# A change to a kernel

A Trainium2 kernel in raw Bass. Each change is traced through the code before it is run; then its result is given, and at the end why.

## The inputs

From the reference program:

~~~python
D_MODEL = 1024
BATCH = 1
SEQ = 512
DEPTH = 2
N_MIXERS = 2
ROPE_THETA = 500000.0
RMS_EPS = 1e-6
Q_BLOCK = 128
MLA_HEADS = 16
MLA_NOPE = 128
MLA_ROPE = 64
MLA_V = 128
MLA_QK = MLA_NOPE + MLA_ROPE
MLA_Q_LORA = 384
MLA_KV_LORA = 256
MLA_IN = MLA_Q_LORA + MLA_KV_LORA + MLA_ROPE + MLA_HEADS * MLA_V
NSA_HEADS = 16
NSA_GROUPS = 4
NSA_HPG = NSA_HEADS // NSA_GROUPS
NSA_DK = 96
NSA_DV = 64
NSA_ROT = NSA_DK // 4
CMP_LEN = 32
CMP_STRIDE = 16
SEL_LEN = 64
N_SELECT = 16
WINDOW = 512
NSA_Q_BLOCK = 64
SEL_FORCE = 1e4
NSA_SIZES = (NSA_HEADS * NSA_DK,
             NSA_GROUPS * NSA_DK, NSA_GROUPS * NSA_DV,
             NSA_GROUPS * NSA_DK, NSA_GROUPS * NSA_DV,
             NSA_GROUPS * NSA_DK, NSA_GROUPS * NSA_DV,
             3 * NSA_HEADS, NSA_HEADS * NSA_DV)
NSA_IN = sum(NSA_SIZES)
kernel_name = "hybrid_mla_nsa_gated_trunk"
_drawn_inputs = setup_inputs
def setup_inputs(seed: int = 0) -> dict:
    key = jax.random.key(seed)
    k = jax.random.split(key, 24)
    n_mla = (DEPTH + N_MIXERS - 1) // N_MIXERS
    n_nsa = (DEPTH + N_MIXERS - 2) // N_MIXERS
    def dense(kk, shape):
        return jax.random.normal(kk, shape, jnp.float32) * shape[-2] ** -0.5
    def gain(kk, shape):
        return 1.0 + 0.05 * jax.random.normal(kk, shape, jnp.float32)
    x = jax.random.normal(k[0], (BATCH, SEQ, D_MODEL), jnp.float32)
    offsets = jax.random.randint(k[1], (BATCH, 1), 0, 1024, dtype=jnp.int32)
    positions = offsets + jnp.arange(SEQ, dtype=jnp.int32)[None, :]
    return {
        "x": x,
        "positions": positions,
        "norm_g": gain(k[2], (DEPTH, D_MODEL)),
        "mla_w_in": dense(k[3], (n_mla, D_MODEL, MLA_IN)),
        "mla_g_cq": gain(k[4], (n_mla, MLA_Q_LORA)),
        "mla_w_uq": dense(k[5], (n_mla, MLA_Q_LORA, MLA_HEADS * MLA_QK)),
        "mla_g_ckv": gain(k[6], (n_mla, MLA_KV_LORA)),
        "mla_w_ukv": dense(k[7], (n_mla, MLA_KV_LORA, MLA_HEADS * (MLA_NOPE + MLA_V))),
        "mla_g_q": gain(k[8], (n_mla, MLA_QK)),
        "mla_g_k": gain(k[9], (n_mla, MLA_QK)),
        "mla_w_out": dense(k[10], (n_mla, MLA_HEADS * MLA_V, D_MODEL)),
        "nsa_w_in": dense(k[11], (n_nsa, D_MODEL, NSA_IN)),
        "nsa_g_q": gain(k[12], (n_nsa, NSA_DK)),
        "nsa_g_k": gain(k[13], (n_nsa, 3, NSA_DK)),
        "nsa_pe_k": 0.02 * jax.random.normal(k[14], (n_nsa, CMP_LEN, NSA_DK), jnp.float32),
        "nsa_w1_k": dense(k[15], (n_nsa, CMP_LEN * NSA_DK, NSA_DK)),
        "nsa_w2_k": dense(k[16], (n_nsa, NSA_DK, NSA_DK)),
        "nsa_pe_v": 0.02 * jax.random.normal(k[17], (n_nsa, CMP_LEN, NSA_DV), jnp.float32),
        "nsa_w1_v": dense(k[18], (n_nsa, CMP_LEN * NSA_DV, NSA_DV)),
        "nsa_w2_v": dense(k[19], (n_nsa, NSA_DV, NSA_DV)),
        "nsa_w_out": dense(k[20], (n_nsa, NSA_HEADS * NSA_DV, D_MODEL)),
    }
def setup_inputs(seed=0):
    import zlib
    import numpy as np
    out = dict(_drawn_inputs(seed))
    spreads = {}
    factors = {'norm_g': 3.798,
     'mla_g_cq': 8.0,
     'mla_g_ckv': 7.961,
     'mla_g_q': 8.0,
     'mla_g_k': 8.0,
     'nsa_g_q': 8.0,
     'nsa_g_k': 8.0,
     'nsa_pe_k': 8.0,
     'nsa_pe_v': 64.0}
    for name, (base, spread) in spreads.items():
        noise = np.random.default_rng([zlib.crc32(name.encode()), seed]).standard_normal(out[name].shape)
        drawn = base * np.exp(spread * noise) if base else spread * noise
        out[name] = __import__('jax').numpy.asarray(drawn.astype(out[name].dtype))
    for name, factor in factors.items():
        out[name] = (out[name] * factor).astype(out[name].dtype)
    return out
~~~

## The kernel

This version passes the check below. Parts that the changes do not touch are left out, as marked.

~~~python
from contextlib import ExitStack
import numpy as np
import concourse.bass as bass
from concourse import mybir
F32 = mybir.dt.float32
F32R = mybir.dt.float32r
BF16 = mybir.dt.bfloat16
I32 = mybir.dt.int32
ACT = mybir.ActivationFunctionType
ALU = mybir.AluOpType
AX = mybir.AxisListType
P = 128
SEQ, DM = 512, 1024
NT = SEQ // P
# ... lines 15 to 17 left out
FLOOR = -1e20
H = 16
NOPE, ROPE, DV0 = 128, 64, 128
QK = NOPE + ROPE
HQK = QK // 2
# ... lines 23 to 27 left out
WQ, WKV = QK, NOPE + DV0
G, HPG, DK, DV = 4, 4, 96, 64
# ... lines 30 to 32 left out
NCMP = (SEQ - LCMP) // STRIDE + 1
NC = 32
QW = H * DK
# ... lines 36 to 39 left out
FREQS = HALF0 + HALF1
# ... lines 41 to 49 left out
        self.eng, self.sem, self.n, self.base = eng, sem, 0, 0
    def link(self, ins):
        ins.then_inc(self.sem, 1)
        self.n += 1
        self.eng.wait_ge(self.sem, self.base + self.n)
    def enter(self, i, steps):
        self.start, self.steps = self.base + self.n, steps
        self.base, self.n = self.start + i * steps, 0
    def leave(self, trips):
        assert self.n == self.steps, (self.n, self.steps)
        self.base, self.n = self.start + trips * self.steps, 0
def mm3(nc, out, a, b, start, stop):
    nc.tensor.matmul(out, a[0], b[0], start=start, stop=False)
    nc.tensor.matmul(out, a[0], b[1], start=False, stop=False)
    return nc.tensor.matmul(out, a[1], b[0], start=False, stop=stop)
def trunk(nc, x, positions, inv_freq, norm_g, mla_w_in, mla_g_cq, mla_w_uq, mla_g_ckv, mla_w_ukv,
          mla_g_q, mla_g_k, mla_w_out, nsa_w_in, nsa_g_q, nsa_g_k, nsa_pe_k, nsa_w1_k, nsa_w2_k,
          nsa_pe_v, nsa_w1_v, nsa_w2_v, nsa_w_out, out):
    with ExitStack() as whole:
        names = set()
        def sem(name):
            assert name not in names
            names.add(name)
            return whole.enter_context(nc.semaphore(name))
        def sb(ctx, name, shape, dt=F32):
            return ctx.enter_context(nc.sbuf_tensor(name, shape, dt))
        keep = lambda name, shape, dt=F32: sb(whole, name, shape, dt)
        whole.enter_context(nc.allow_non_contiguous_dma(reason="gains and positions are short"))
        bank = [whole.enter_context(nc.psum_tensor(f"bank{b}", [P, 512], F32)) for b in range(8)]
        x_sb = keep("x_sb", [P, NT, DM])
        ident = keep("ident", [P, P])
        identb = keep("identb", [P, P], BF16)
        causal = keep("causal", [P, P], BF16)
        cmask = keep("cmask", [P, NT, NC])
# ... lines 84 to 263 left out
        def transpose_block(ctx, tag, src, kt, gain, dst_hi, dst_lo, norm=None, before=None):
# ... lines 265 to 338 left out
        with ExitStack() as layer:
# ... lines 340 to 392 left out
            with ExitStack() as ctx:
# ... lines 394 to 404 left out
                prob = sb(ctx, "prob", [P, 2, SEQ])
                probT = sb(ctx, "probT", [P, 2, SEQ])
                negmax = sb(ctx, "negmax", [P, 2, NT])
# ... lines 408 to 415 left out
                x_done, x_hi = sem("x_done"), sem("x_hi")
                s_done, max_done, exp_done = sem("s_done"), sem("max_done"), sem("exp_done")
                t_done, pt_ready, pv_done, o_free = sem("t_done"), sem("pt_ready"), sem("pv_done"), sem("o_free")
# ... lines 419 to 422 left out
                def positive(v):
# ... lines 424 to 438 left out
                def heads(eng, step):
                    with eng.Fori(0, H - 4, 2) as h:
                        step(h, 0, True, True)
                        step(h + 1, 1, True, True)
                    for h in range(H - 4, H):
                        step(h, h % 2, h + 1 < H, h + 2 < H)
                @block.tensor
                def _(pe):
                    def project(n, a, t):
# ... lines 448 to 451 left out
                        tok = slice(t * P, (t + 1) * P)
# ... lines 453 to 455 left out
                        for k in range(KKV):
                            last = mm3(nc, p_bank[t % 2][:, WQ:WQ + WKV],
# ... lines 458 to 460 left out
                    def turn(n, t):
# ... lines 462 to 465 left out
                        for part in range(4):
                            src = (qn, kn)[part // 2][:, t, (part % 2) * HQK:(part % 2 + 1) * HQK]
                            last = nc.tensor.transpose(x_bank[t % 2][0:HQK, part * P:(part + 1) * P], src, ident[:, :])
                        last.then_inc(x_done, 1)
                    def scores(h, a, i):
                        if i == 0:
                            pe.wait_ge(x_free, 4 * h + 4)
                        tok, keys = slice(i * P, (i + 1) * P), (i + 1) * P
                        dst = score_bank[i % 2]
                        for part in range(2):
                            mm3(nc, dst[:, 0:keys], (qkT_hi[a][:, part, tok], qkT_lo[a][:, part, tok]),
                                (qkT_hi[a][:, 2 + part, 0:keys], qkT_lo[a][:, 2 + part, 0:keys]),
                                start=part == 0, stop=False)
                        nc.tensor.matmul(dst[:, tok], identb[:, :], causal[:, :], start=False,
                                         stop=True).then_inc(s_done, 1)
                    def turn_probs(h, i):
                        pe.wait_ge(exp_done, 4 * h + i + 1)
                        if i == NT - 1:
                            pe.wait_ge(pt_ready, 4 * h + i)
                        for j in range(i + 1):
                            last = nc.tensor.transpose(pt_bank[:, j * P:(j + 1) * P],
                                                       prob[:, i % 2, j * P:(j + 1) * P], ident[:, :])
                        last.then_inc(t_done, 1)
                    def values(h, i):
                        pe.wait_ge(pt_ready, 4 * h + i + 1)
                        pe.wait_ge(o_free, 4 * h + i + 1)
                        for j in range(i + 1):
                            last = nc.tensor.matmul(o_bank[:, 0:DV0], probT[:, i % 2, j * P:(j + 1) * P],
                                                    v_all[:, j, bass.ds(h * DV0, DV0)],
                                                    start=j == 0, stop=j == i)
                        last.then_inc(pv_done, 1)
                    def step(h, a, x, p):
                        for i in range(NT):
                            scores(h, a, i)
                            if x:
                                turn(h + 1, i)
                            if i >= 2:
                                values(h, i - 2)
                            if i >= 1:
                                turn_probs(h, i - 1)
                            if p:
                                project(h + 2, a, i)
                        turn_probs(h, 3)
                        values(h, 2)
                        values(h, 3)
# ... lines 511 to 517 left out
                def _(act):
# ... lines 519 to 523 left out
                    def stats(n, t):
# ... lines 525 to 528 left out
                        nc.scalar.activation(sq_junk[:, 0:QK], src[:, 0:QK], ACT.Square, scale=float(QK) ** -0.5,
                                             accum_out=ms[:, t, 0:1])
# ... lines 531 to 534 left out
                    def high(n, a, t):
                        act.wait_ge(x_done, 4 * n + t + 1)
                        nc.scalar.activation(qkT_hi[a][:, :, t * P:(t + 1) * P],
                                             x_bank[t % 2][0:HQK, :].rearrange("p (a t) -> p a t", a=4),
                                             ACT.Copy).then_inc(x_hi, 1)
                    def exponential(h, a, i):
                        act.wait_ge(max_done, 4 * h + i + 1)
                        keys = (i + 1) * P
                        nc.scalar.activation(prob[:, i % 2, 0:keys], score_bank[i % 2][:, 0:keys], ACT.Exp,
                                             bias=negmax[:, a, i:i + 1], accum_out=rowsum[:, a, i:i + 1]
                                             ).then_inc(exp_done, 1)
# ... lines 546 to 549 left out
                    def step(h, a, x, p):
                        for i in range(NT):
                            exponential(h, a, i)
                            if x:
                                high(h + 1, 1 - a, i)
                            if i == 0 and (not isinstance(h, int) or h + 3 < H):
                                split_weights(h + 3, 1 - a)
                            if i >= 2:
                                probs_out(h, i - 1)
                            if p:
                                stats(h + 2, i)
# ... lines 561 to 600 left out
                def _(dve):
# ... lines 602 to 615 left out
                    def low(n, a, t):
                        dve.wait_ge(x_hi, 4 * n + t + 1)
                        at = slice(t * P, (t + 1) * P)
                        nc.vector.tensor_tensor(qkT_lo[a][:, :, at],
                                                x_bank[t % 2][0:HQK, :].rearrange("p (a t) -> p a t", a=4),
                                                qkT_hi[a][:, :, at].bitcast(F32), ALU.subtract).then_inc(x_free, 1)
                    def maximum(h, a, i):
                        dve.wait_ge(s_done, 4 * h + i + 1)
                        nc.vector.tensor_reduce(negmax[:, a, i:i + 1], score_bank[i % 2][:, 0:(i + 1) * P], AX.X,
                                                ALU.max, negate=True).then_inc(max_done, 1)
                    def probs_out(h, i):
                        dve.wait_ge(t_done, 4 * h + i + 1)
                        nc.vector.tensor_copy(probT[:, i % 2, 0:(i + 1) * P],
                                              pt_bank[:, 0:(i + 1) * P]).then_inc(pt_ready, 1)
                    def gate(h, a, i):
                        o.link(nc.vector.reciprocal(rinv[:, i:i + 1], rowsum[:, a, i:i + 1]))
                        dve.wait_ge(pv_done, 4 * h + i + 1)
                        at = z_sb[:, i, bass.ds(h * DV0, DV0)]
                        nc.vector.scalar_tensor_tensor(at, o_bank[:, 0:DV0], rinv[:, i:i + 1], at, ALU.mult,
                                                       ALU.mult).then_inc(o_free, 1)
                    def step(h, a, x, p):
                        for i in range(NT):
                            maximum(h, a, i)
                            if x:
                                low(h + 1, 1 - a, i)
                            if i == 0 and (not isinstance(h, int) or h + 3 < H):
                                split_weights(h + 3, 1 - a)
                            if i == 1:
                                probs_out(h, 0)
                            if i >= 2:
                                gate(h, a, i - 2)
                            if p and i >= 1:
                                scale(h + 2, i - 1)
                        probs_out(h, 3)
                        gate(h, a, 2)
                        if p:
                            scale(h + 2, 3)
                        gate(h, a, 3)
# ... lines 654 to 663 left out
                    with dve.Fori(0, H - 4, 2) as h:
                        o.base, o.n = h * NT, 0
                        step(h, 0, True, True)
                        step(h + 1, 1, True, True)
                    o.base, o.n = (H - 4) * NT, 0
                    for h in range(H - 4, H):
                        step(h, h % 2, h + 1 < H, h + 2 < H)
            with ExitStack() as ph:
                o_hi = sb(ph, "o_hi", [P, ZZ // P, SEQ], F32R)
                o_lo = sb(ph, "o_lo", [P, ZZ // P, SEQ], F32R)
                with ExitStack() as ctx:
                    transpose_block(ctx, "o0", z_sb, ZZ // P, None, o_hi, o_lo)
                with ExitStack() as ctx:
                    def evacuate(what, t, c0, width, acc):
                        at = x_sb[:, t, bass.ds(c0, width)]
                        return nc.vector.tensor_tensor(at, acc, at, ALU.add)
                    run_stream(ctx, [(mla_w_out[0], 0, CW, DM // CW, "x")], o_hi, o_lo, evacuate, "dve")
# ... lines 681 to 687 stand in the diff
                h_hi = sb(ph, "h1_hi", [P, DM // P, SEQ], F32R)
                h_lo = sb(ph, "h1_lo", [P, DM // P, SEQ], F32R)
                with ExitStack() as ctx:
                    transpose_block(ctx, "x1", x_sb, DM // P, g_x[:, 1, :], h_hi, h_lo, norm=[(0, DM)])
                with ExitStack() as ctx:
                    def evacuate(what, t, c0, width, acc):
                        dst = {"q": qs, "kv": kv, "g": gates, "z": z_sb}[what]
                        return nc.vector.tensor_copy(dst[:, t, bass.ds(c0, width)], acc)
                    w = nsa_w_in[0]
                    run_stream(ctx, [(w, 0, CW, QW // CW, "q"), (w, QW, G * DK, KVW // (G * DK), "kv"),
                                     (w, QW + KVW, GW, 1, "g"), (w, QW + KVW + GW, CW, Z1 // CW, "z")],
                               h_hi, h_lo, evacuate, "dve")
            kT_hi = sb(mixer, "kT_hi", [DK, 2, G, SEQ], F32R)
            kT_lo = sb(mixer, "kT_lo", [DK, 2, G, SEQ], F32R)
            kcT_hi = sb(mixer, "kcT_hi", [DK, G, NC], F32R)
            kcT_lo = sb(mixer, "kcT_lo", [DK, G, NC], F32R)
            v_diag = sb(mixer, "v_diag", [P, G, NT, DV])
            with ExitStack() as ctx:
# ... lines 706 to 718 left out
                loaded1, dve_s, mean_ready, factor1 = sem("loaded1"), sem("dve_o1"), sem("mean_ready1"), sem("factor1")
                normed_b, turned1, copied1 = sem("normed1"), sem("turned1"), sem("copied1")
                hi1, silu1, gate1, pool_s, spread = sem("hi1"), sem("silu1"), sem("gate1"), sem("pool_o1"), sem("spread1")
# ... lines 722 to 729 left out
                def norm_rotate(dve, o, view, heads, gain, t, rows, number):
# ... lines 731 to 733 left out
                    nc.vector.tensor_reduce(mean[0:rows, 0:heads], s, AX.X, ALU.add).then_inc(mean_ready, 1)
# ... lines 735 to 761 left out
                def _(pe):
                    for g in range(G):
                        for t in range(NT):
                            last = nc.tensor.transpose(bank[g][0:DK, t * P:(t + 1) * P],
                                                       kv[:, t, KC + g * DK:KC + (g + 1) * DK], ident[:, :])
                        last.then_inc(turned1, 1)
                    for g in range(G):
                        for t in range(NT):
                            last = nc.tensor.transpose(bank[4 + g][0:DV, t * P:(t + 1) * P],
# ... lines 771 to 775 left out
                    nc.tensor.transpose(bank[0][0:DV, LCMP:2 * LCMP], pev[:, :],
                                        ident[0:LCMP, 0:LCMP]).then_inc(turned1, 1)
                    pe.wait_ge(copied1, 9)
                    for w1, srcT, peT, bb, bh, d in ((w1k, kcT, pekT, 1, 2, DK), (w1v, vcT, pevT, 3, 4, DV)):
# ... lines 780 to 782 left out
                        for l in range(LCMP):
                            rhs = srcT[:, :, l:l + (NCMP - 1) * STRIDE + 1:STRIDE]
                            last = nc.tensor.matmul(bank[bh][0:d, 0:G * NCMP].rearrange("p (g n) -> p g n", g=G),
                                                    w1[:, l, :], rhs, start=l == 0, stop=l == LCMP - 1)
                        last.then_inc(turned1, 1)
                    pe.wait_ge(silu1, 2)
                    for g in range(G):
                        last = nc.tensor.matmul(bank[5][0:NC, g * DK:(g + 1) * DK], hidk[:, g, :], w2k[:, :],
                                                start=True, stop=True)
                    last.then_inc(turned1, 1)
                    for g in range(G):
                        last = nc.tensor.matmul(bank[6][0:NC, g * DV:(g + 1) * DV], hidv[:, g, :], w2v[:, :],
                                                start=True, stop=True)
                    last.then_inc(turned1, 1)
                    pe.wait_ge(normed_b, 1)
                    for g in range(G):
                        last = nc.tensor.transpose(bank[7][0:DK, g * NC:(g + 1) * NC], kcmp[:, g, :],
                                                   ident[0:NC, 0:NC])
                    last.then_inc(turned1, 1)
                    pe.wait_ge(normed_b, 1 + len(work))
                    for b, c0 in enumerate((KS, KW)):
                        for g in range(G):
# ... lines 805 to 808 left out
                            for t in range(NT):
                                last = nc.tensor.transpose(bank[u % 4][0:DK, t * P:(t + 1) * P],
                                                           kv[:, t, c0 + g * DK:c0 + (g + 1) * DK], ident[:, :])
                            last.then_inc(turned1, 1)
                @block.scalar
                def _(act):
                    nc.scalar.activation(gates[:, :, :], gates[:, :, :], ACT.Sigmoid)
# ... lines 816 to 818 left out
                    act.wait_ge(copied1, 11)
                    nc.scalar.activation(hidk[:, :, 0:NCMP], bank[2][0:DK, 0:G * NCMP].rearrange("p (g n) -> p g n", g=G),
                                         ACT.Silu, bias=biask[:, 0:1]).then_inc(silu1, 1)
                    nc.scalar.activation(hidv[:, :, 0:NCMP], bank[4][0:DV, 0:G * NCMP].rearrange("p (g n) -> p g n", g=G),
                                         ACT.Silu, bias=biasv[:, 0:1]).then_inc(silu1, 1)
                    act.wait_ge(turned1, 14)
                    nc.scalar.activation(kcT_hi[:, :, :], bank[7][0:DK, 0:G * NC].rearrange("p (g n) -> p g n", g=G),
                                         ACT.Copy).then_inc(hi1, 1)
                    for u in range(2 * G):
                        act.wait_ge(turned1, 15 + u)
                        nc.scalar.activation(kT_hi[:, u // G, u % G, :], bank[u % 4][0:DK, :],
                                             ACT.Copy).then_inc(hi1, 1)
                @block.gpsimd
                def _(pool):
# ... lines 833 to 840 stand in the diff
                        o.link(nc.gpsimd.tensor_scalar(m, m, 1.0 / DK, EPS, ALU.mult, ALU.add))
                        nc.gpsimd.tensor_tensor(m, m, minus_half[0:rows, 0:heads], ALU.pow).then_inc(factor1, 1)
                @block.vector
                def _(dve):
                    o = Order(dve, dve_s)
                    for g in range(G):
                        dve.wait_ge(turned1, g + 1)
                        nc.vector.tensor_copy(kcT[:, g, :], bank[g][0:DK, :]).then_inc(copied1, 1)
                    for g in range(G):
                        dve.wait_ge(turned1, G + g + 1)
                        nc.vector.tensor_copy(vcT[:, g, :], bank[4 + g][0:DV, :]).then_inc(copied1, 1)
                    dve.wait_ge(turned1, 9)
                    nc.vector.tensor_copy(pekT[:, :], bank[0][0:DK, 0:LCMP])
                    nc.vector.tensor_copy(pevT[:, :], bank[0][0:DV, LCMP:2 * LCMP]).then_inc(copied1, 1)
                    dve.wait_ge(turned1, 11)
                    dve.wait_ge(spread, 1)
                    nc.vector.tensor_copy(biask[:, :], bank[1][0:DK, 0:1]).then_inc(copied1, 1)
                    nc.vector.tensor_copy(biasv[:, :], bank[3][0:DV, 0:1]).then_inc(copied1, 1)
                    dve.wait_ge(turned1, 13)
                    nc.vector.tensor_copy(vcmp[:, :, :], bank[6][0:NC, 0:G * DV].rearrange("p (g d) -> p g d", g=G)
                                          ).then_inc(spread, 1)
                    o.link(nc.vector.tensor_copy(kcmp[:, :, :],
                                                 bank[5][0:NC, 0:G * DK].rearrange("p (g d) -> p g d", g=G)))
                    norm_rotate(dve, o, kcmp[:, :, :], G, gk1[:, 0, :], NT, NC, 1)
                    dve.wait_ge(hi1, 1)
                    nc.vector.tensor_tensor(kcT_lo[:, :, :], bank[7][0:DK, 0:G * NC].rearrange("p (g n) -> p g n", g=G),
                                            kcT_hi[:, :, :].bitcast(F32), ALU.subtract).then_inc(copied1, 1)
                    for number, (view, heads, gain, t) in enumerate(work):
                        norm_rotate(dve, o, view(), heads, gain, t, P, number + 2)
                    for u in range(2 * G):
                        dve.wait_ge(hi1, 2 + u)
                        nc.vector.tensor_tensor(kT_lo[:, u // G, u % G, :], bank[u % 4][0:DK, :],
                                                kT_hi[:, u // G, u % G, :].bitcast(F32),
                                                ALU.subtract).then_inc(copied1, 1)
# ... lines 875 to 886 stand in the diff
                c_eT = sb(ctx, "c_eT", [P, P])
                c_max = sb(ctx, "c_max", [P, NT])
                c_sum = sb(ctx, "c_sum", [P, NT])
# ... lines 890 to 1071 stand in the diff
                o_lo = sb(ph, "o1_lo", [P, Z1 // P, SEQ], F32R)
                with ExitStack() as ctx:
                    transpose_block(ctx, "o1", z_sb, Z1 // P, None, o_hi, o_lo)
                with ExitStack() as ctx:
                    def evacuate(what, t, c0, width, acc):
                        at = x_sb[:, t, bass.ds(c0, width)]
                        return nc.vector.tensor_tensor(at, acc, at, ALU.add)
                    run_stream(ctx, [(nsa_w_out[0], 0, CW, DM // CW, "x")], o_hi, o_lo, evacuate, "dve")
                with ExitStack() as ctx:
                    stored = sem("stored")
                    block = ctx.enter_context(nc.Block())
                    @block.sync
                    def _(sp):
                        for t in range(NT):
                            sp.dma_start(out[0, t * P:(t + 1) * P, :], x_sb[:, t, :]).then_inc(stored, 16)
# ... lines 1087 to 1105 left out
~~~

## The check

Each version is built for the chip and then run in the instruction-level simulator with its race detector on. The run must end, and the outputs must be finite and agree with the reference within bounds. A version can fail by a data race, a semaphore race, a deadlock, NaN or inf, wrong values, a read of memory that it has not written, or a refusal by the build. The simulator fills memory that was never written with NaN and refuses most reads of bytes that still belong to an earlier tile.

## Change 1, to the kernel above

~~~diff
--- before.py
+++ after.py
@@ -681,7 +681,7 @@
         with ExitStack() as layer:
             z_sb = sb(layer, "z1_sb", [P, NT, Z1])
             mixer = ExitStack()
-            qs = sb(mixer, "qs", [P, NT, QW + DK])
+            qs = sb(mixer, "qs", [P, NT, QW])
             kv = sb(mixer, "kv", [P, NT, KVW])
             gates = sb(mixer, "gates", [P, NT, GW])
             with ExitStack() as ph:
@@ -833,8 +833,7 @@
                     o = Order(pool, pool_s)
                     nc.gpsimd.memset(hidk[:, :, :], 0.0)
                     nc.gpsimd.memset(hidv[:, :, :], 0.0)
-                    nc.gpsimd.memset(v_diag[:, :, :, :], 0.0)
-                    nc.gpsimd.memset(qs[:, :, QW:QW + DK], 0.0).then_inc(spread, 1)
+                    nc.gpsimd.memset(v_diag[:, :, :, :], 0.0).then_inc(spread, 1)
                     for number, (rows, heads) in enumerate([(NC, G)] + [(P, w[1]) for w in work]):
                         pool.wait_ge(mean_ready, number + 1)
                         m = mean[0:rows, 0:heads]
@@ -875,12 +874,12 @@
             with ExitStack() as ctx:
                 U = 2 * NT
                 q_stage = sb(ctx, "q_stage", [P, NT, DK])
-                qT_hi = sb(ctx, "qT_hi", [DK, SEQ], F32R)
-                qT_lo = sb(ctx, "qT_lo", [DK, SEQ], F32R)
+                qT_hi = [sb(ctx, f"qT_hi{a}", [DK, SEQ], F32R) for a in range(2)]
+                qT_lo = [sb(ctx, f"qT_lo{a}", [DK, SEQ], F32R) for a in range(2)]
                 prob = sb(ctx, "prob1", [P, 3, SEQ])
                 probT = sb(ctx, "probT1", [P, 2, SEQ])
-                negmax = sb(ctx, "negmax1", [P, U])
-                sums = sb(ctx, "sums1", [P, U])
+                negmax = sb(ctx, "negmax1", [P, 2, U])
+                sums = sb(ctx, "sums1", [P, 2, U])
                 coef = sb(ctx, "coef1", [P, U])
                 c_s = sb(ctx, "c_s", [P, NT, NC])
                 c_e = sb(ctx, "c_e", [P, NT, NC])
@@ -890,182 +889,232 @@
                 c_coef = sb(ctx, "c_coef", [P, NT])
                 o_sw = sb(ctx, "o_sw", [P, NT, 2, DV])
                 o_c = sb(ctx, "o_c", [P, NT, DV])
-                score_bank, pt_bank, o_bank, c_bank, x_bank = bank[0:3], bank[3:5], bank[5], bank[6], bank[7]
-                x_done, x_hi, q_ready = sem("x_done1"), sem("x_hi1"), sem("q_ready1")
+                score_bank, pt_bank, o_bank, c_bank = bank[0:3], bank[3:5], bank[5:7], bank[7]
+                x_done, x_hi, q_ready, q_staged = sem("x_done1"), sem("x_hi1"), sem("q_ready1"), sem("q_staged")
                 s_done, max_done, exp_done = sem("s_done1"), sem("max_done1"), sem("exp_done1")
                 t_done, pt_ready, pv_done = sem("t_done1"), sem("pt_ready1"), sem("pv_done1")
-                pt_ready_act = sem("pt_ready_act1")
-                c_done, c_shift, c_exp, ct_done, ct_ready, cv_done = (sem(n) for n in (
-                    "c_done", "c_shift", "c_exp", "ct_done", "ct_ready", "cv_done"))
+                pt_ready_act, coef_done = sem("pt_ready_act1"), sem("coef_done")
+                c_done, c_left, c_shift, c_exp, ct_done, ct_ready, cv_done, cv_left = (sem(n) for n in (
+                    "c_done", "c_left", "c_shift", "c_exp", "ct_done", "ct_ready", "cv_done", "cv_left"))
                 o_left, mixed, dve_s, pool_s = sem("o_left"), sem("mixed"), sem("dve_o2"), sem("pool_o2")
-                coef_done, q_staged = sem("coef_done"), sem("q_staged")
                 block = ctx.enter_context(nc.Block())
-                positive = lambda v: not isinstance(v, int) or v > 0
-                by_act = (1, 2, 5, 6)
+                by_act = (1, 3, 5, 6, 7)
                 n_act, n_dve = len(by_act), U - len(by_act)
+                keys_of = lambda u: (u // 2 + 1) * P
+                def heads(eng, step):
+                    step(0, 0, False, True)
+                    step(1, 1, True, True)
+                    with eng.Fori(1, H // 2 - 1) as pair:
+                        step(2 * pair, 0, True, True)
+                        step(2 * pair + 1, 1, True, True)
+                    step(H - 2, 0, True, True)
+                    step(H - 1, 1, True, False)
                 @block.tensor
                 def _(pe):
                     def turn_q(n):
                         pe.wait_ge(q_staged, n + 1)
                         for t in range(NT):
-                            last = nc.tensor.transpose(x_bank[0:DK, t * P:(t + 1) * P],
+                            last = nc.tensor.transpose(c_bank[0:DK, t * P:(t + 1) * P],
                                                        q_stage[:, t, :], ident[:, :])
                         last.then_inc(x_done, 1)
-                    def scores(h, g, u):
+                    def scores(h, a, u):
                         i, b = u // 2, u % 2
                         tok, keys = slice(i * P, (i + 1) * P), (i + 1) * P
                         dst = score_bank[u % 3]
-                        mm3(nc, dst[:, 0:keys], (qT_hi[:, tok], qT_lo[:, tok]),
-                            (kT_hi[:, b, g, 0:keys], kT_lo[:, b, g, 0:keys]), start=True, stop=False)
+                        mm3(nc, dst[:, 0:keys], (qT_hi[a][:, tok], qT_lo[a][:, tok]),
+                            (kT_hi[:, b, h // HPG, 0:keys], kT_lo[:, b, h // HPG, 0:keys]), start=True, stop=False)
                         nc.tensor.matmul(dst[:, tok], identb[:, :], causal[:, :], start=False,
                                          stop=True).then_inc(s_done, 1)
+                    def compressed_scores(h, a):
+                        for i in range(NT):
+                            tok = slice(i * P, (i + 1) * P)
+                            last = mm3(nc, c_bank[:, i * NC:(i + 1) * NC], (qT_hi[a][:, tok], qT_lo[a][:, tok]),
+                                       (kcT_hi[:, h // HPG, :], kcT_lo[:, h // HPG, :]), start=True, stop=True)
+                        last.then_inc(c_done, 1)
                     def turn_probs(h, u):
                         pe.wait_ge(exp_done, U * h + u + 1)
-                        i = u // 2
-                        for j in range(i + 1):
+                        for j in range(u // 2 + 1):
                             last = nc.tensor.transpose(pt_bank[u % 2][:, j * P:(j + 1) * P],
                                                        prob[:, u % 3, j * P:(j + 1) * P], ident[:, :])
                         last.then_inc(t_done, 1)
-                    def values(h, g, u):
+                    def values(h, a, u):
                         i, b = u // 2, u % 2
                         if u in by_act:
                             pe.wait_ge(pt_ready_act, n_act * h + by_act.index(u) + 1)
                         else:
-                            pe.wait_ge(pt_ready, n_dve * h + u + 1 - sum(a < u for a in by_act))
-                        if u == 0:
-                            pe.wait_ge(o_left, h + 1)
+                            pe.wait_ge(pt_ready, n_dve * h + u + 1 - sum(v < u for v in by_act))
+                        if u == 0 and (not isinstance(h, int) or h >= 2):
+                            pe.wait_ge(o_left, h - 1)
                         for j in range(i + 1):
                             c0 = (VS, VW)[b]
-                            last = nc.tensor.matmul(o_bank[:, u * DV:(u + 1) * DV], probT[:, u % 2, j * P:(j + 1) * P],
-                                                    kv[:, j, bass.ds(c0 + g * DV, DV)], start=j == 0, stop=j == i)
+                            last = nc.tensor.matmul(o_bank[a][:, u * DV:(u + 1) * DV],
+                                                    probT[:, u % 2, j * P:(j + 1) * P],
+                                                    kv[:, j, bass.ds(c0 + (h // HPG) * DV, DV)],
+                                                    start=j == 0, stop=j == i)
                         last.then_inc(pv_done, 1)
+                    def step(h, a, prev, nxt):
+                        for k in range(U):
+                            if k < U - 2:
+                                scores(h, a, k + 2)
+                            turn_probs(h, k)
+                            if k == 1 and nxt:
+                                pe.wait_ge(c_left, h + 1)
+                                turn_q(h + 1)
+                            if k == 3:
+                                if nxt:
+                                    pe.wait_ge(q_ready, h + 2)
+                                pe.wait_ge(c_exp, h + 1)
+                                nc.tensor.transpose(c_bank[:, 0:P], c_e[:, :, :].rearrange("p i n -> p (i n)"),
+                                                    ident[:, :]).then_inc(ct_done, 1)
+                            if k == 5:
+                                pe.wait_ge(ct_ready, h + 1)
+                                nc.tensor.matmul(c_bank[:, 0:NT * DV], c_eT[:, :],
+                                                 v_diag[:, h // HPG, :, :].rearrange("p i d -> p (i d)"),
+                                                 start=True, stop=True).then_inc(cv_done, 1)
+                            if k:
+                                values(h, a, k - 1)
+                            elif prev:
+                                values(h - 1, 1 - a, U - 1)
+                            if k == U - 1 and nxt:
+                                pe.wait_ge(cv_left, h + 1)
+                                compressed_scores(h + 1, 1 - a)
+                            if k >= U - 2 and nxt:
+                                scores(h + 1, 1 - a, k + 2 - U)
                     turn_q(0)
-                    with pe.Fori(0, G) as g:
-                        with pe.Fori(0, HPG) as hh:
-                            h = g * HPG + hh
-                            pe.wait_ge(q_ready, h + 1)
-                            pe.wait_ge(o_left, h + 1)
-                            for i in range(NT):
-                                tok = slice(i * P, (i + 1) * P)
-                                last = mm3(nc, c_bank[:, i * NC:(i + 1) * NC], (qT_hi[:, tok], qT_lo[:, tok]),
-                                           (kcT_hi[:, g, :], kcT_lo[:, g, :]), start=True, stop=True)
-                            last.then_inc(c_done, 1)
-                            for u in range(U + 3):
-                                if u < U:
-                                    scores(h, g, u)
-                                if u == U:
-                                    turn_q(h + 1)
-                                if 2 <= u < U + 2:
-                                    turn_probs(h, u - 2)
-                                if u >= 3:
-                                    values(h, g, u - 3)
-                                if u == 4:
-                                    pe.wait_ge(c_exp, h + 1)
-                                    nc.tensor.transpose(c_bank[:, 0:P], c_e[:, :, :].rearrange("p i n -> p (i n)"),
-                                                        ident[:, :]).then_inc(ct_done, 1)
-                                if u == 6:
-                                    pe.wait_ge(ct_ready, h + 1)
-                                    nc.tensor.matmul(c_bank[:, 0:NT * DV], c_eT[:, :],
-                                                     v_diag[:, g, :, :].rearrange("p i d -> p (i d)"),
-                                                     start=True, stop=True).then_inc(cv_done, 1)
+                    pe.wait_ge(q_ready, 1)
+                    compressed_scores(0, 0)
+                    scores(0, 0, 0)
+                    scores(0, 0, 1)
+                    heads(pe, step)
+                    values(H - 1, 1, U - 1)
                 @block.scalar
                 def _(act):
-                    def high(n):
+                    def high(n, a):
                         act.wait_ge(x_done, n + 1)
-                        nc.scalar.activation(qT_hi[:, :], x_bank[0:DK, :], ACT.Copy).then_inc(x_hi, 1)
-                    high(0)
-                    with act.Fori(0, H) as h:
-                        for u in range(U + 2):
-                            if u < U:
-                                act.wait_ge(max_done, U * h + u + 1)
-                                keys = (u // 2 + 1) * P
-                                nc.scalar.activation(prob[:, u % 3, 0:keys], score_bank[u % 3][:, 0:keys], ACT.Exp,
-                                                     bias=negmax[:, u:u + 1], accum_out=sums[:, u:u + 1]
-                                                     ).then_inc(exp_done, 1)
-                            if u == 1:
+                        nc.scalar.activation(qT_hi[a][:, :], c_bank[0:DK, :], ACT.Copy).then_inc(x_hi, 1)
+                    def exponential(h, a, u):
+                        act.wait_ge(max_done, U * h + u + 1)
+                        nc.scalar.activation(prob[:, u % 3, 0:keys_of(u)], score_bank[u % 3][:, 0:keys_of(u)],
+                                             ACT.Exp, bias=negmax[:, a, u:u + 1], accum_out=sums[:, a, u:u + 1]
+                                             ).then_inc(exp_done, 1)
+                    def step(h, a, prev, nxt):
+                        for k in range(U):
+                            if k < U - 2:
+                                exponential(h, a, k + 2)
+                            if k in by_act:
+                                act.wait_ge(t_done, U * h + k + 1)
+                                nc.scalar.activation(probT[:, k % 2, 0:keys_of(k)], pt_bank[k % 2][:, 0:keys_of(k)],
+                                                     ACT.Copy).then_inc(pt_ready_act, 1)
+                            if k == 1:
+                                if nxt:
+                                    high(h + 1, 1 - a)
                                 act.wait_ge(c_shift, h + 1)
                                 nc.scalar.activation(c_e[:, :, :], c_s[:, :, :], ACT.Exp).then_inc(c_exp, 1)
-                            if u - 2 in by_act:
-                                if u - 2 == by_act[-1]:
-                                    high(h + 1)
-                                act.wait_ge(t_done, U * h + u - 2 + 1)
-                                keys = ((u - 2) // 2 + 1) * P
-                                nc.scalar.activation(probT[:, (u - 2) % 2, 0:keys], pt_bank[(u - 2) % 2][:, 0:keys],
-                                                     ACT.Copy).then_inc(pt_ready_act, 1)
+                            if k >= U - 2 and nxt:
+                                exponential(h + 1, 1 - a, k + 2 - U)
+                    high(0, 0)
+                    exponential(0, 0, 0)
+                    exponential(0, 0, 1)
+                    heads(act, step)
                 @block.gpsimd
                 def _(pool):
                     o = Order(pool, pool_s)
                     def stage(n):
                         nc.gpsimd.tensor_copy(q_stage[:, :, :], qs[:, :, bass.ds(n * DK, DK)]).then_inc(q_staged, 1)
-                    stage(0)
-                    nc.gpsimd.memset(o_c[:, :, :], 0.0).then_inc(mixed, 1)
-                    with pool.Fori(0, H) as h:
-                        o.enter(h, 2)
-                        pool.wait_ge(x_done, h + 1)
-                        stage(h + 1)
-                        pool.wait_ge(o_left, h + 2)
+                    def mix(h):
+                        pool.wait_ge(o_left, h + 1)
                         o.link(nc.gpsimd.tensor_tensor(o_c[:, :, :], o_c[:, :, :], o_sw[:, :, 0, :], ALU.add))
                         o.link(nc.gpsimd.tensor_tensor(o_c[:, :, :], o_c[:, :, :], o_sw[:, :, 1, :], ALU.add))
                         at = z_sb[:, :, bass.ds(h * DV, DV)]
                         nc.gpsimd.tensor_tensor(at, o_c[:, :, :], at, ALU.mult).then_inc(mixed, 1)
-                        o.leave(H)
+                    def step(h, a, prev, nxt):
+                        if not isinstance(h, int) or h + 2 < H:
+                            pool.wait_ge(x_done, h + 2)
+                            stage(h + 2)
+                        if prev:
+                            o.base, o.n = 2 * (h - 1), 0
+                            mix(h - 1)
+                    stage(0)
+                    pool.wait_ge(x_done, 1)
+                    stage(1)
+                    heads(pool, step)
+                    mix(H - 1)
                 @block.vector
                 def _(dve):
                     o = Order(dve, dve_s)
-                    def low(n):
+                    def low(n, a):
                         dve.wait_ge(x_hi, n + 1)
-                        nc.vector.tensor_tensor(qT_lo[:, :], x_bank[0:DK, :], qT_hi[:, :].bitcast(F32),
+                        nc.vector.tensor_tensor(qT_lo[a][:, :], c_bank[0:DK, :], qT_hi[a][:, :].bitcast(F32),
                                                 ALU.subtract).then_inc(q_ready, 1)
-                    nc.vector.memset(coef[:, :], 0.0).then_inc(o_left, 1)
-                    dve.wait_ge(o_left, 1)
-                    low(0)
-                    with dve.Fori(0, H) as h:
-                        o.enter(h, 7)
-                        gate = gates[:, :, bass.ds(h * 3, 3)]
-                        dve.wait_ge(c_done, h + 1)
-                        o.link(nc.vector.tensor_tensor(c_s[:, :, :], c_bank[:, 0:NT * NC].rearrange("p (i n) -> p i n", n=NC),
-                                                       cmask[:, :, :], ALU.add))
-                        o.link(nc.vector.tensor_reduce(c_max[:, :], c_s[:, :, :], AX.X, ALU.max))
-                        o.link(nc.vector.tensor_scalar(c_max[:, :], c_max[:, :], FLOOR, None, ALU.max))
-                        nc.vector.tensor_tensor(c_s[:, :, :], c_s[:, :, :],
-                                                c_max[:, :].unsqueeze(2).to_broadcast([P, NT, NC]),
-                                                ALU.subtract).then_inc(c_shift, 1)
-                        for u in range(U + 2):
-                            if u < U:
-                                dve.wait_ge(s_done, U * h + u + 1)
-                                nc.vector.tensor_reduce(negmax[:, u:u + 1], score_bank[u % 3][:, 0:(u // 2 + 1) * P],
-                                                        AX.X, ALU.max, negate=True).then_inc(max_done, 1)
-                            if u == 3:
+                    def maximum(h, a, u):
+                        dve.wait_ge(s_done, U * h + u + 1)
+                        nc.vector.tensor_reduce(negmax[:, a, u:u + 1], score_bank[u % 3][:, 0:keys_of(u)],
+                                                AX.X, ALU.max, negate=True).then_inc(max_done, 1)
+                    def leave(h, a):
+                        o.link(nc.vector.reciprocal(coef[:, :], sums[:, a, :]))
+                        two = coef[:, :].rearrange("p (i b) -> p i b", b=2)
+                        nc.vector.tensor_tensor(two, two, gates[:, :, bass.ds(h * 3 + 1, 2)],
+                                                ALU.mult).then_inc(coef_done, 1)
+                        dve.wait_ge(coef_done, h + 1)
+                        dve.wait_ge(pv_done, U * h + U)
+                        nc.vector.tensor_tensor(o_sw[:, :, :, :].rearrange("p i b d -> p (i b) d"),
+                                                o_bank[a][:, :].rearrange("p (u d) -> p u d", d=DV),
+                                                coef[:, :].unsqueeze(2).to_broadcast([P, U, DV]),
+                                                ALU.mult).then_inc(o_left, 1)
+                    def step(h, a, prev, nxt):
+                        o.base, o.n = 7 * h, 0
+                        for k in range(U):
+                            if k < U - 2:
+                                maximum(h, a, k + 2)
+                            if k == 0:
+                                dve.wait_ge(c_done, h + 1)
+                                nc.vector.tensor_tensor(c_s[:, :, :],
+                                                        c_bank[:, 0:NT * NC].rearrange("p (i n) -> p i n", n=NC),
+                                                        cmask[:, :, :], ALU.add).then_inc(c_left, 1)
+                                dve.wait_ge(c_left, h + 1)
+                                o.link(nc.vector.tensor_reduce(c_max[:, :], c_s[:, :, :], AX.X, ALU.max))
+                                o.link(nc.vector.tensor_scalar(c_max[:, :], c_max[:, :], FLOOR, None, ALU.max))
+                                nc.vector.tensor_tensor(c_s[:, :, :], c_s[:, :, :],
+                                                        c_max[:, :].unsqueeze(2).to_broadcast([P, NT, NC]),
+                                                        ALU.subtract).then_inc(c_shift, 1)
+                            if k not in by_act:
+                                dve.wait_ge(t_done, U * h + k + 1)
+                                nc.vector.tensor_copy(probT[:, k % 2, 0:keys_of(k)],
+                                                      pt_bank[k % 2][:, 0:keys_of(k)]).then_inc(pt_ready, 1)
+                            if k == 1 and prev:
+                                leave(h - 1, 1 - a)
+                            elif k == 1:
+                                o.link(nc.vector.memset(coef[:, :], 0.0))
+                            if k == 2:
+                                if nxt:
+                                    low(h + 1, 1 - a)
                                 dve.wait_ge(c_exp, h + 1)
                                 o.link(nc.vector.tensor_reduce(c_sum[:, :], c_e[:, :, :], AX.X, ALU.add))
                                 o.link(nc.vector.tensor_scalar(c_sum[:, :], c_sum[:, :], 1e-30, None, ALU.max))
                                 o.link(nc.vector.reciprocal(c_coef[:, :], c_sum[:, :]))
-                                nc.vector.tensor_tensor(c_coef[:, :], c_coef[:, :], gate[:, :, 0], ALU.mult)
-                            if u == 5:
+                                o.link(nc.vector.tensor_tensor(c_coef[:, :], c_coef[:, :],
+                                                               gates[:, :, bass.ds(h * 3, 1)].rearrange("p t g -> p (t g)"),
+                                                               ALU.mult))
+                            if k == 4:
                                 dve.wait_ge(ct_done, h + 1)
                                 nc.vector.tensor_copy(c_eT[:, :], c_bank[:, 0:P]).then_inc(ct_ready, 1)
-                            if 0 <= u - 2 and u - 2 not in by_act:
-                                if u - 2 == U - 1:
-                                    low(h + 1)
-                                dve.wait_ge(t_done, U * h + u - 2 + 1)
-                                keys = ((u - 2) // 2 + 1) * P
-                                nc.vector.tensor_copy(probT[:, (u - 2) % 2, 0:keys],
-                                                      pt_bank[(u - 2) % 2][:, 0:keys]).then_inc(pt_ready, 1)
-                        o.link(nc.vector.reciprocal(coef[:, :], sums[:, :]))
-                        nc.vector.tensor_tensor(coef[:, :].rearrange("p (i b) -> p i b", b=2),
-                                                coef[:, :].rearrange("p (i b) -> p i b", b=2), gate[:, :, 1:3], ALU.mult
-                                                ).then_inc(coef_done, 1)
-                        dve.wait_ge(coef_done, h + 1)
-                        dve.wait_ge(cv_done, h + 1)
-                        dve.wait_ge(mixed, h + 1)
-                        nc.vector.tensor_tensor(o_c[:, :, :], c_bank[:, 0:NT * DV].rearrange("p (i d) -> p i d", d=DV),
-                                                c_coef[:, :].unsqueeze(2).to_broadcast([P, NT, DV]), ALU.mult)
-                        dve.wait_ge(pv_done, U * h + U)
-                        nc.vector.tensor_tensor(o_sw[:, :, :, :].rearrange("p i b d -> p (i b) d"),
-                                                o_bank[:, :].rearrange("p (u d) -> p u d", d=DV),
-                                                coef[:, :].unsqueeze(2).to_broadcast([P, U, DV]),
-                                                ALU.mult).then_inc(o_left, 1)
-                        o.leave(H)
+                            if k == 6:
+                                if prev:
+                                    dve.wait_ge(mixed, h)
+                                dve.wait_ge(cv_done, h + 1)
+                                nc.vector.tensor_tensor(o_c[:, :, :],
+                                                        c_bank[:, 0:NT * DV].rearrange("p (i d) -> p i d", d=DV),
+                                                        c_coef[:, :].unsqueeze(2).to_broadcast([P, NT, DV]),
+                                                        ALU.mult).then_inc(cv_left, 1)
+                            if k >= U - 2 and nxt:
+                                maximum(h + 1, 1 - a, k + 2 - U)
+                        assert o.n == 7, o.n
+                    low(0, 0)
+                    maximum(0, 0, 0)
+                    maximum(0, 0, 1)
+                    heads(dve, step)
+                    o.base, o.n = 7 * H, 0
+                    leave(H - 1, 1)
             mixer.close()
             with ExitStack() as ph:
                 o_hi = sb(ph, "o1_hi", [P, Z1 // P, SEQ], F32R)
~~~

### Trace

1. The hunks.
   - `qs` shrinks to `QW` columns.
   - The `memset` of the `qs` tail goes, and its `spread` increment moves to the `v_diag` memset.
   - `qT_hi`/`qT_lo` become two buffers, and `negmax`/`sums` gain a parity index.
   - `o_bank` becomes banks 5 and 6. `c_bank` becomes bank 7 and takes over what `x_bank` held.
   - Semaphores `c_left` and `cv_left` are new. `by_act` becomes (1,3,5,6,7).
   - All five engines are rewritten as a software pipeline over heads with `step(h, a, prev, nxt)`. Heads 0, 1, 14 and 15 are unrolled and `pair` runs 1..6.

2. `qs` tail. Does anything still read column 1536 or above? `stage(n)` runs for n = 0, 1 and h+2 under `h + 2 < H`. The loop's h reaches 13, giving n = 15; h = 14 and 15 stage nothing. The last slice is 1440:1536, in bounds. `spread` still gets one increment from the pool at that point, after all three memsets.

3. Bank 7 through head h.
   - `compressed_scores(h)` raises `c_done` to h+1. The vector add reads it and raises `c_left`.
   - PE at k=1 waits `c_left` h+1, then `turn_q(h+1)` overwrites. Scalar `high` waits `x_done` h+2, vector `low` waits `x_hi` h+2 and raises `q_ready` to h+2.
   - PE at k=3 waits `q_ready` h+2 and `c_exp` h+1, then transposes. Vector copies after `ct_done` and raises `ct_ready`.
   - PE at k=5 waits `ct_ready`, and vector reads after `cv_done` and raises `cv_left`. PE at k=7 waits `cv_left` before the next scores.
   - For h=15 the `q_ready` wait is absent, but nothing was turned either, and `c_exp` 16 follows `c_shift`, which follows the read. No two engines meet in the bank.

4. Score banks. `scores(h, k+2)` writes bank (k+2)%3, last used by unit k-1; `turn_probs(h, k-1)` waited `exp_done` 8h+k. At the turn of heads, unit 0 of h+1 takes bank 0 from unit 6, and `turn_probs(h,6)` at k=6 waited 8h+7 just before. Unit 1 takes bank 1 from unit 7 after the 8h+8 wait. Unit 2 takes bank 2 from unit 5. All are ordered.

5. `prob` slots use the same modulus. The exponential waits on `max_done`, which follows `s_done`, raised by a matmul issued after the transposes that read the old slot. The Trainium skill's TensorE page says matmuls start and complete in program order, so that chain holds.

6. `pt_bank` and `probT`. `turn_probs(h,k)` overwrites slot k%2, whose unit k-2 was waited for by `values(h,k-2)` in iteration k-1. At k=0 and 1 the predecessors are units 6 and 7 of h-1, covered by `values` at k=7 and at k=0. Counts: scalar 5 per head; vector 3 per head, for u = 0, 2, 4 giving 1, 2, 3. They match the wait expression.

7. `o_bank[a]`. Head 2's unit 0 waits `o_left` 1, raised by `leave(0,0)` in step 1. Heads 0 and 1 are first users. Head 15 waits 14. Each `leave` waits `pv_done` 8h+8, so no reader meets a PE write in its bank.

8. `qT` buffers. `high(h+1)` writes parity 1-a, last read by the scores of h-1, all issued before `turn_q(h+1)`. PE passes `q_ready` h+2 at k=3, before `scores(h+1,0)` at k=6.

9. Order counters. Vector per step: two links at k=0, one at k=1 (`leave` or the memset), four at k=2, total 7. The final `leave` has base 112, right. Pool: two per `mix`, base 2(h-1); the last `mix(15)` continues from base 28, n=2, i.e. 30. Right.

10. Pool and `o_c`/`o_sw`. Vector at k=6 waits `mixed` h, so `mix(h-1)` has ended before `o_c` is overwritten, and before `leave(h)` overwrites `o_sw` in the next step. `mix(h-1)` needs `o_left` h from k=1, before k=6. `stage(h+2)` waits `x_done` h+2, raised at PE k=1 from `q_staged` h+2, staged one step earlier. No cycle is seen.

11. `sums`. `leave` begins with `reciprocal(coef[:, :], sums[:, a, :])`, and the `pv_done` wait stands after it. What orders this read after the eight `accum_out` writes by scalar? In a regular step h, `leave(h-1)` is at k=1. At k=0 vector waited `t_done` 8h+1, from PE's `turn_probs(h,0)`, which had waited `exp_done` 8h+1. That covers units 0..7 of head h-1. Closed for leave(0) to leave(14).

12. The last one, `leave(H - 1, 1)`, follows step 15 with no later head. Vector's waits in step 15 from k=4 on:
   - k=4: `s_done` 127, `t_done` 125 (unit 4), `ct_done` 16.
   - k=5: `maximum(15,1,7)` waits `s_done` 128, then raises `max_done` to 128, the very permission for the unit 7 exponential.
   - k=6: 6 is in `by_act`, so there is no `t_done` wait; `mixed` 15 and `cv_done` 16.
   - k=7: 7 is in `by_act` and `nxt` is False, so nothing.

13. Does any of these imply `exp_done` 127 or 128? `s_done` 128 comes from `scores(15,7)` at PE k=5, after `turn_probs(15,4)` and after `values(15,3)`, which waited for scalar's copy of unit 3, issued behind exponential 5, so exponentials up to unit 5. `cv_done` 16 is at PE k=5 after `turn_probs(15,5)`, which waited `exp_done` 126, so units 0..5. `mixed` 15 comes from `mix(14)`, which depends on `o_left` 15, from `leave(14)` early in step 15. Thus units 6 and 7 stay unordered with the reciprocal. Scalar writes `sums[:, 1, 6:8]` while vector reads it. The removed version ended on vector's own `t_done` wait for unit 7 because 7 was not in `by_act`; that wait left with the new tuple. `pv_done` 128 would imply it but comes after the read.

14. Is the window real? After `maximum(15,7)` vector needs only `cv_done` and one 256-column product, while scalar still has exponential 7 over 512 columns. The overlap is plausible, and no semaphore excludes it. A stale read would take the head 13 sum, giving finite wrong values, but the race detector should report the access pair first.

15. Remaining: `h // HPG` as a loop-register expression indexes `kT_hi`, `kcT_hi` and `v_diag`. Whether the expression builder takes the floor division is not shown in the printed lines; the Trainium skill does not say. Operands are otherwise legal: pool touches only SBUF, and matmul outputs stay within a 2 KiB bank (8·64 fp32 = 512). `c_e` rewrites follow `c_shift`, after vector's earlier `ct_done` wait.

16. Weighing: the last `reciprocal` over `sums` lacks ordering with scalar's units 6 and 7 on every schedule. A refusal over `h // HPG` is only possible. The forecast is a data race on `sums1` at the tail.

Verdict before the run: it fails with a data race (chance of passing: 8 in 100).

### Result

The version failed with a data race.

~~~text
RaceCondition: Single-core race (core 0)
READ(sums1) without proper synchronization with prior op WRITE(sums1) which is Activation instruction #725, but this READ is only synchronized with Activation instructions through #724.
Prior Instruction I-6335 : ACT Activation wait:S[max_done1]>=127 out=[dt.float32@prob1_set:[[1536, 128], [1, 512]], dt.float32@sums1_set+14:[[16, 128], [1, 1]]] in=[dt.float32@bank0_set:[[512, 128], [1, 512]], dt.float32@negmax1_set+14:[[16, 128], [1, 1]], 1, 0] func=ActivationFunctionType.Exp  update:S[exp_done1]++1
Current Instruction I-6874 : DVE Reciprocal out=[dt.float32@coef1_set:[[8, 128], [1, 8]]] in=[dt.float32@sums1_set+8:[[16, 128], [1, 8]]]  update:S[dve_o2]++1
~~~

## Trying a fix

Steps 12 and 13 found it: the READ of `sums1` is the reciprocal in `leave(H - 1, 1)`. The WRITE at `sums1_set+14` is a=1, unit 6, waiting for `max_done1` 127. Before that read the vector engine must have `exp_done` 128; the earlier leaves are covered.

~~~diff
--- before.py
+++ after.py
@@ -1115,4 +1115,5 @@
                     heads(dve, step)
                     o.base, o.n = 7 * H, 0
+                    dve.wait_ge(exp_done, U * H)
                     leave(H - 1, 1)
             mixer.close()
~~~

`exp_done` rises once per unit, eight per head over 16 heads, so 128 is its final count and all `accum_out` writes precede the last reciprocal. Both last exponentials need only `max_done` 127 and 128, already raised by the vector engine, so no cycle arises. The `Order` counts do not change. What remains is a fault that the race hid: after the read stand only the last `o_sw` product, `mix(H - 1)` and the output projection, plus the comparison of values. Chance of passing: 87 in 100.

The patched version passed the check.

The patched version passed in the simulator, which shows the race gone; it was not run on a chip. The patch cures the fault and gives up only a possible overlap of the last `coef` work with the last exponentials. The wait need not be on `exp_done` itself: `pv_done` 128 implies `exp_done` 128, so moving that wait ahead of the reciprocal would serve too. The words "need only `max_done` 127 and 128" leave out the earlier waits in the scalar queue, such as `c_shift` 16 and `t_done` 124; the vector work that these depend on is issued before the new wait, so there is still no cycle. The forecast's "only" is wrong: the product with `gates`, `transpose_block` and the store to `out` also follow the read.

## Why change 1 failed

The Trainium skill's Architecture page gives the rule: engines run in parallel and are ordered only through semaphores. A wait that follows a read does not protect it.

Before the change, `by_act` left unit 7 to the vector engine, so its own `t_done` wait for that unit stood before the reciprocal and covered every exponential of the head. A chip could take a stale head 13 sum (not run).

The trace in hindsight. The forecast was right. Steps 12 and 13 decided it: no vector wait in step 15 implies `exp_done` 127 or 128. The message confirms unit 6 and stops there.

Two steps contain false words, neither affecting the finding. Step 1 says "All five engines are rewritten"; the diff rewrites four blocks: tensor, scalar, gpsimd and vector. Step 14 says vector "needs only `cv_done`" after `maximum(15,7)`; it also waits `mixed` 15, as step 12 lists.

Step 15's doubt about `h // HPG` is settled, since the program was built and simulated. The step 11 argument for `leave(0)` to `leave(14)` agrees with the code, and the patched version, which adds a wait only before `leave(H - 1, 1)`, passed.

To carry over. When a loop is pipelined across heads and work moves between engines, check the epilogue call separately: list which waits still precede each access to data that another engine writes or reads, here the `accum_out` sums, when no next step exists to supply them.
